# A change to a kernel

A Trainium2 kernel in Tile for eight cores. Each change is traced through the code before it is run; then its result is given, and at the end why.

## The inputs

From the reference program:

~~~python
D_MODEL = 1024
BATCH = 1
SEQ = 2048
DEPTH = 1
CHUNK = 64
QBLK = 128
MIX_WIDTH = D_MODEL
DIFF_QK_DIM = 64
DIFF_V_DIM = 2 * DIFF_QK_DIM
DIFF_HEADS = (MIX_WIDTH // 2) // DIFF_V_DIM
SB_DIM = 64
SB_HEADS = (MIX_WIDTH // 2) // SB_DIM
NUM_BUCKETS = 32
MAX_DISTANCE = 128
D_FF = ((8 * D_MODEL + 3 * 256 - 1) // (3 * 256)) * 256
EPS = 1e-6
DIFF_Q_COLS = DIFF_HEADS * 2 * DIFF_QK_DIM
DIFF_V_COLS = DIFF_HEADS * DIFF_V_DIM
SB_COLS = SB_HEADS * SB_DIM
IN_COLS = 2 * DIFF_Q_COLS + DIFF_V_COLS + 3 * SB_COLS
SPLIT_POINTS = (DIFF_Q_COLS, 2 * DIFF_Q_COLS, 2 * DIFF_Q_COLS + DIFF_V_COLS,
                2 * DIFF_Q_COLS + DIFF_V_COLS + SB_COLS,
                2 * DIFF_Q_COLS + DIFF_V_COLS + 2 * SB_COLS)
kernel_name = "hymba_diffattn_stickbreaking_block"
_drawn_inputs = setup_float32
def setup_float32(seed: int = 0) -> dict:
    key = jax.random.key(0)
    ks = jax.random.split(key, 20)
    f32 = jnp.float32
    def gain(k, shape):
        return 1.0 + 0.05 * jax.random.normal(k, shape, f32)
    return {
        "x": jax.random.normal(ks[0], (BATCH, SEQ, D_MODEL), f32),
        "norm1_w": gain(ks[1], (DEPTH, D_MODEL)),
        "w_in": jax.random.normal(ks[2], (DEPTH, D_MODEL, IN_COLS), f32) * D_MODEL ** -0.5,
        "q_norm_w": gain(ks[3], (DEPTH, DIFF_QK_DIM)),
        "k_norm_w": gain(ks[4], (DEPTH, DIFF_QK_DIM)),
        "lambda_q1": 0.1 * jax.random.normal(ks[5], (DEPTH, DIFF_QK_DIM), f32),
        "lambda_k1": 0.1 * jax.random.normal(ks[6], (DEPTH, DIFF_QK_DIM), f32),
        "lambda_q2": 0.1 * jax.random.normal(ks[7], (DEPTH, DIFF_QK_DIM), f32),
        "lambda_k2": 0.1 * jax.random.normal(ks[8], (DEPTH, DIFF_QK_DIM), f32),
        "diff_out_norm_w": gain(ks[9], (DEPTH, DIFF_V_DIM)),
        "sb_out_norm_w": gain(ks[10], (DEPTH, SB_DIM)),
        "w_out": jax.random.normal(ks[11], (DEPTH, MIX_WIDTH, D_MODEL), f32) * MIX_WIDTH ** -0.5,
        "norm2_w": gain(ks[12], (DEPTH, D_MODEL)),
        "w_gate": jax.random.normal(ks[13], (DEPTH, D_MODEL, D_FF), f32) * D_MODEL ** -0.5,
        "w_up": jax.random.normal(ks[14], (DEPTH, D_MODEL, D_FF), f32) * D_MODEL ** -0.5,
        "w_down": jax.random.normal(ks[15], (DEPTH, D_FF, D_MODEL), f32) * D_FF ** -0.5,
        "rel_bias": 0.5 * jax.random.normal(ks[16], (NUM_BUCKETS, DIFF_HEADS), f32),
    }
def setup_float32(seed=0):
    import zlib
    import numpy as np
    out = dict(_drawn_inputs(seed))
    spreads = {}
    factors = {'lambda_q1': 8.0, 'lambda_k2': 3.289}
    for name, (base, spread) in spreads.items():
        noise = np.random.default_rng([zlib.crc32(name.encode()), seed]).standard_normal(out[name].shape)
        drawn = base * np.exp(spread * noise) if base else spread * noise
        out[name] = __import__('jax').numpy.asarray(drawn.astype(out[name].dtype))
    for name, factor in factors.items():
        out[name] = (out[name] * factor).astype(out[name].dtype)
    return out
def setup_inputs():
    return {k: jnp.asarray(v).astype(jnp.bfloat16) for k, v in setup_float32(0).items()}
~~~

## The kernel

This version passes the check below. Parts that the changes do not touch are left out, as marked.

~~~python
import numpy as np
import concourse.bass as bass
import concourse.tile as tile
from concourse import mybir
from concourse.kernels.custom_comms.mesh import (
    tile_mesh_allgather_device,
    tile_mesh_alltoall_device,
)
AF = mybir.ActivationFunctionType
ALU = mybir.AluOpType
AX = mybir.AxisListType
BF = mybir.dt.bfloat16
F32 = mybir.dt.float32
GROUPS = [list(range(8))]
EPS = 1e-6
NEG = -30000.0
DEBUG = True
def input_shard_spec():
    return {"rel_bias": (None, ("core_a", "core_b"))}
def _bucket(rel):
    nb, max_exact, max_distance = 16, 8, 128
    ret = (rel > 0).astype(np.int64) * nb
    n = np.abs(rel)
    nf = np.maximum(n, 1).astype(np.float32)
    large = max_exact + (
        np.log(nf / np.float32(max_exact))
        / np.float32(np.log(max_distance / max_exact))
        * np.float32(nb - max_exact)
    ).astype(np.int64)
    large = np.minimum(large, nb - 1)
    return ret + np.where(n < max_exact, n, large)
def _constants():
    import ml_dtypes
    bf = ml_dtypes.bfloat16
    ident = np.eye(128, dtype=np.float32)
    rev = ident[:, ::-1]
    p = np.arange(128)
    k = 127 - np.arange(128)
    sbmask = np.where(k[None, :] >= p[:, None], NEG, 0.0)
    cst = np.concatenate([ident, rev, sbmask], axis=1).astype(bf)
    s = np.arange(384)
    onehot = (_bucket(127 - s)[None, :] == np.arange(32)[:, None]).astype(bf)
    comp = np.repeat((np.arange(8) % 2)[:, None], 128, axis=1).astype(np.float32)
    return cst, onehot, comp
class Plan:
    ENGINES = ("PE", "ACT", "DVE", "POOL", "SP", "NONE")
    def __init__(self, slots, t0=0.0):
        self.slots = {k: [t0] * n for k, n in slots.items()}
        self.tasks = []
        self.t0 = t0
        self.holders = {}
    def add(self, eng, cost, fn, deps=(), prio=0.0, acq=(), rel=(), lat=0.0, after=0.0):
        t = {
            "eng": eng, "cost": cost, "fn": fn, "deps": [d for d in deps if d is not None],
            "prio": (prio, len(self.tasks)), "acq": acq, "rel": rel, "lat": lat, "after": after,
            "end": None,
        }
        self.tasks.append(t)
        return t
    def run(self):
        free = {e: self.t0 for e in self.ENGINES}
        pending = list(self.tasks)
        users = {}
        for t in self.tasks:
# ... lines 65 to 68 left out
        while pending:
            best = None
            for e in self.ENGINES:
                cands = []
                for t in pending:
                    if t["eng"] != e or any(d["end"] is None for d in t["deps"]):
                        continue
                    r = max(free[e], t["after"])
                    for d in t["deps"]:
                        same = d["eng"] == e
                        gap = 0.0 if same and e == "PE" else (0.07 if same else 0.2)
                        r = max(r, d["end"] + d["lat"] + gap)
                    ok = True
                    for pool, _ in t["acq"]:
                        if not self.slots[pool]:
                            ok = False
                            break
                        r = max(r, min(self.slots[pool]))
                    if ok:
                        cands.append((r, t))
                if not cands:
                    continue
                te = min(c[0] for c in cands)
                near = [c for c in cands if c[0] <= te + 0.04]
                c = min(near, key=lambda c: c[1]["prio"])
                if best is None or c[0] < best[0]:
                    best = (c[0], c[1], e)
            if best is None:
                for t in pending[:400]:
                    if all(d["end"] is not None for d in t["deps"]):
                        print("STUCK", t["eng"], t["fn"].__qualname__[-60:], t["prio"], t["acq"])
                print("STUCK", self.slots)
            assert best is not None, "no schedulable task"
            start, t, e = best
            for pool, key in t["acq"]:
                s = self.slots[pool]
                s.remove(min(s))
            t["end"] = start + t["cost"]
            if e != "NONE":
                free[e] = t["end"]
            for r in t["rel"]:
                users[r] -= 1
                last[r] = max(last.get(r, 0.0), t["end"])
                if users[r] == 0:
                    self.slots[r[0]].append(last[r] + 0.2)
# ... lines 114 to 118 left out
    def report(self):
        import collections
        nb = int(max(t["end"] for t in self.order) / 10) + 1
        for e in self.ENGINES[:4]:
            h = [0.0] * nb
# ... lines 124 to 128 left out
        for t in self.order:
            n = t["fn"].__qualname__.split("kernel.<locals>.")[-1].split(".")[0] if t["fn"] else "gate"
            a = g.setdefault((n, t["prio"][0]), [1e9, 0])
            a[0] = min(a[0], t["end"] - t["cost"]); a[1] = max(a[1], t["end"])
        for k, v in g.items():
            print("PLAN", k, round(v[0], 1), round(v[1], 1))
def kernel(tc, ins, outs):
# ... lines 136 to 145 left out
    wvec_d = nc.dram_tensor("k_wvec", [1, 384], BF)
    from contextlib import ExitStack
    with ExitStack() as es:
        const = es.enter_context(tc.sbuf_pool(name="const", bufs=1))
        wpool = es.enter_context(tc.sbuf_pool(name="weights", bufs=1))
        pj_cm = tc.sbuf_pool(name="proj", bufs=1, side="right")
        pj = pj_cm.__enter__()
        attn_cm = tc.sbuf_pool(name="attn", bufs=1)
        work_cm = tc.sbuf_pool(name="work", bufs=3)
        small = es.enter_context(tc.sbuf_pool(name="small", bufs=4))
        attn = attn_cm.__enter__()
        work = work_cm.__enter__()
        ps_s = es.enter_context(tc.psum_pool(name="ps_s", bufs=4))
        ps_pd = es.enter_context(tc.psum_pool(name="ps_pd", bufs=1))
        ps_ps = es.enter_context(tc.psum_pool(name="ps_ps", bufs=1))
        ps_d = es.enter_context(tc.psum_pool(name="ps_d", bufs=2))
        xres = [const.tile([128, 1024], BF, name=f"x{h}") for h in range(2)]
        def load_x(h):
            nc.sync.dma_start(
                out=xres[h][:], in_=x[0, bass.ds(pid * 128 + h * 1024, 128), :]
            )
        ET = mybir.EngineType
        ENG = {ET.PE, ET.Activation, ET.DVE, ET.Pool, ET.SP}
# ... lines 169 to 171 left out
        mhalf = const.tile([128, 16], F32, name="mhalf")
        nc.vector.memset(mhalf[:], -0.5)
        warm = const.tile([128, 1], F32, name="warm")
        nc.scalar.activation(warm[:], mhalf[:, 0:1], AF.Tanh)
        cst = const.tile([128, 384], BF, name="cst")
        nc.scalar.dma_start(out=cst[:], in_=cst_d[:, :])
        ident, rev, sbmask = (cst[:, k * 128 : (k + 1) * 128] for k in range(3))
        w1t = pj.tile([128, 8], BF, name="w1t")
        nc.scalar.dma_start(out=w1t[:], in_=ins["norm1_w"][0, :].rearrange("(c p) -> p c", p=128))
        revf = pj.tile([128, 128], F32, name="revf")
        nc.scalar.dma_start(out=revf[:], in_=revf_d[:, :])
        win = pj.tile([128, 8, 448], BF, name="win")
        hd = pid // 2
# ... lines 185 to 192 left out
        ):
            nc.sync.dma_start(
                out=win[:, :, dst : dst + width], in_=wv[:, :, bass.ds(src, width)]
            )
        load_x(1)
        relb = const.tile([32, 1], BF, name="relb")
        nc.sync.dma_start(out=relb[:], in_=ins["rel_bias"][:, :])
        oneh = pj.tile([32, 384], BF, name="oneh")
        nc.sync.dma_start(out=oneh[:], in_=onehot_d[:, :])
        qkw = const.tile([64, 2], BF, name="qkw")
        nc.sync.dma_start(out=qkw[:, 0:1], in_=ins["q_norm_w"][0, :].unsqueeze(1))
        nc.sync.dma_start(out=qkw[:, 1:2], in_=ins["k_norm_w"][0, :].unsqueeze(1))
        lamv = const.tile([128, 4, 64], BF, name="lamv")
        for n, nm in enumerate(("lambda_q1", "lambda_k1", "lambda_q2", "lambda_k2")):
            nc.sync.dma_start(out=lamv[:, n, :], in_=ins[nm][0:1, :].to_broadcast([128, 64]))
        comp = const.tile([128, 1], F32, name="comp")
        nc.sync.dma_start(out=comp[:], in_=comp_d[bass.ds(pid, 1), :].rearrange("o p -> p o"))
        b15 = const.tile([128, 1], BF, name="b15")
        nc.sync.dma_start(out=b15[:], in_=ins["rel_bias"][15:16, :].to_broadcast([128, 1]))
        wsb = const.tile([128, 64], BF, name="wsb")
        nc.sync.dma_start(out=wsb[:], in_=ins["sb_out_norm_w"][0:1, :].to_broadcast([128, 64]))
        wdo = const.tile([128, 128], BF, name="wdo")
        nc.sync.dma_start(out=wdo[:], in_=ins["diff_out_norm_w"][0:1, :].to_broadcast([128, 128]))
        def scale_win(eng, dst, width):
            eng.tensor_tensor(
                out=win[:, :, dst : dst + width], in0=win[:, :, dst : dst + width],
                in1=w1t[:].unsqueeze(2).to_broadcast([128, 8, width]), op=ALU.mult,
            )
        qtd = attn.tile([128, 16, 128], BF, name="qtd")
        qts = attn.tile([128, 16, 128], BF, name="qts")
        ktd = attn.tile([128, 16, 128], BF, name="ktd")
        kt = attn.tile([128, 16, 128], BF, name="kt")
        vt = attn.tile([128, 16, 194], BF, name="vt")
        send = [attn.tile([128, 8, 192], BF, name=f"send{h}") for h in range(2)]
        NF = 3
        fac = [attn.tile([128, 514], F32, name=f"fac{n}") for n in range(NF)]
        nc.vector.memset(qtd[64:128, :, :], 0.0)
        nc.vector.memset(qts[0:64, :, :], 0.0)
        nc.gpsimd.memset(ktd[64:128, :, :], 1.0)
        nc.vector.memset(vt[:, :, 192:193], 1.0)
        for n in range(NF):
            nc.vector.memset(fac[n][:, 0:1], 1.0)
        ones1 = pj.tile([1, 1], F32, name="ones1")
        nc.vector.memset(ones1[:], 1.0)
        pieces = ((0, 0, 4), (0, 4, 8), (1, 0, 8))
        uT = [pj.tile([128, 8, (b - a) * 128], BF, name=f"uT{n}") for n, (h, a, b) in enumerate(pieces)]
        ssall = [pj.tile([1, 8, 128], F32, name=f"ssall{h}") for h in range(2)]
        rcol = const.tile([128, 16], F32, name="rcol")
        ecol = const.tile([128, 16], F32, name="ecol")
        with tc.collective(
            replica_groups=GROUPS, shared_outs=[t[:] for t in uT + ssall], sems=5
        ) as cc:
            def flip(half):
                pt = ps_s.tile([128, 8, 128], BF, name="s")
                for c in range(8):
                    nc.tensor.transpose(
                        pt[:, c, :], xres[half][:, c * 128 : (c + 1) * 128], rev
                    )
                return pt
            def cast(n, mine):
                cc.remote_dma_broadcast_einops(
                    uT[n][:], mine[:].rearrange("p c t -> p (c t)"),
                    remote_sem=cc.sems[n], repeat="R p f -> S p R f",
                )
            def square(half):
                sqj = pj.tile([128, 1024], BF, name="sqj")
                ss = small.tile([128, 1], F32, name="ss1")
                nc.scalar.activation(sqj[:], xres[half][:], AF.Square, accum_out=ss[:])
                return ss
            def row(half, ss):
                prow = ps_d.tile([128, 512], F32, name="pd")
                nc.tensor.matmul(prow[0:1, 0:128], lhsT=ss[:], rhs=revf[:], start=True, stop=True)
                srow = pj.tile([1, 128], F32, name="srow", bufs=2)
                nc.vector.tensor_copy(srow[:], prow[0:1, 0:128])
                cc.remote_dma_broadcast_einops(
                    ssall[half][:], srow[:], remote_sem=cc.sems[3 + half],
                    repeat="R p f -> S p R f",
                )
            mines = [
                pj.tile([128, c1 - c0, 128], BF, name=f"mine{n}")
                for n, (h, c0, c1) in enumerate(pieces)
            ]
            pt = flip(0)
            nc.vector.tensor_copy(mines[0][:], pt[:, 0:4, :])
            nc.scalar.copy(mines[1][:], pt[:, 4:8, :])
            cast(0, mines[0])
            cast(1, mines[1])
            scale_win(nc.vector, 0, 64)
            scale_win(nc.gpsimd, 64, 64)
            scale_win(nc.vector, 128, 64)
            ss = square(0)
            row(0, ss)
            scale_win(nc.gpsimd, 192, 64)
            scale_win(nc.vector, 256, 64)
            scale_win(nc.vector, 320, 128)
            pt = flip(1)
            nc.vector.tensor_copy(mines[2][:, 0:4, :], pt[:, 0:4, :])
            nc.scalar.copy(mines[2][:, 4:8, :], pt[:, 4:8, :])
            cast(2, mines[2])
            ss = square(1)
            row(1, ss)
            for n in range(3):
                cc.wait_inc(cc.sems[n], 16, acquire=[uT[n][:]])
            for half in range(2):
                cc.wait_inc(cc.sems[3 + half], 16, acquire=[ssall[half][:]])
        qkf = const.tile([64, 2], F32, name="qkf")
        wqk = const.tile([64, 1], F32, name="wqk")
        lprod = const.tile([128, 2, 64], F32, name="lprod")
        lsum = const.tile([128, 2], F32, name="lsum")
        lexp = const.tile([128, 2], F32, name="lexp")
        lam1 = const.tile([128, 1], F32, name="lam1")
        coef = const.tile([128, 1], F32, name="coef")
        wdf = const.tile([128, 128], F32, name="wdf")
        wrow = pj.tile([1, 384], BF, name="wrow")
        tb = const.tile([128, 256], BF, name="tb")
        b15f = const.tile([128, 1], F32, name="b15f")
        K = {}
        def k_wqk():
            nc.vector.tensor_copy(qkf[:], qkw[:])
            nc.vector.tensor_scalar(
                out=wqk[:], in0=qkf[:, 0:1], scalar1=qkf[:, 1:2], scalar2=0.125,
                op0=ALU.mult, op1=ALU.mult,
            )
        def k_lam():
            lv = lamv[:].rearrange("p (g t) d -> p g t d", t=2)
            nc.vector.tensor_mul(lprod[:], lv[:, :, 0, :], lv[:, :, 1, :])
            nc.vector.tensor_reduce(out=lsum[:], in_=lprod[:], axis=AX.X, op=ALU.add)
        def k_exp():
            nc.scalar.activation(lexp[:], lsum[:], AF.Exp)
        def k_coef():
            nc.vector.tensor_scalar(
                out=lam1[:], in0=lexp[:, 0:1], scalar1=lexp[:, 1:2], scalar2=1.0 + (0.8 - 0.6),
                op0=ALU.subtract, op1=ALU.add,
            )
            nc.vector.tensor_scalar(
                out=coef[:], in0=lam1[:], scalar1=comp[:], scalar2=-1.0,
                op0=ALU.mult, op1=ALU.mult,
            )
            nc.vector.tensor_scalar(
                out=coef[:], in0=coef[:], scalar1=1.0, scalar2=None, op0=ALU.add
            )
            nc.vector.tensor_scalar(
                out=wdf[:], in0=wdo[:], scalar1=1.0 - (0.8 - 0.6), scalar2=None, op0=ALU.mult
            )
            nc.vector.tensor_copy(b15f[:], b15[:])
        def k_bias():
            K["pw"] = ps_s.tile([128, 512], F32, name="s")
            nc.tensor.matmul(
                K["pw"][0:1, 0:384], lhsT=relb[:], rhs=oneh[:], start=True, stop=True
            )
        def k_row():
            nc.vector.tensor_copy(wrow[:], K["pw"][0:1, 0:384])
        def k_hankel():
            nc.sync.dma_start(out=wvec_d[:, :], in_=wrow[:])
            wap = wvec_d[:, :]
            hank = bass.AP(tensor=wap.tensor, offset=wap.offset, ap=[[1, 128], [1, 256]])
            nc.sync.dma_start(out=tb[:], in_=hank)
        def k_mask():
            nc.vector.memset(tb[0:64, 0:64], NEG)
        RS = {}
        def row_sums(half):
            pc = RS[half] = ps_s.tile([128, 512], F32, name="s")
            for m in range(8):
                nc.tensor.matmul(
                    pc[:, m : m + 1],
                    lhsT=ssall[half][0:1, m, :],
                    rhs=ones1[:], start=True, stop=True,
                )
        def row_ms(half):
            sl = slice(half * 8, half * 8 + 8)
            pc = RS[half]
            ms = RS[half, "m"] = small.tile([128, 8], F32, name="ms_x")
            nc.vector.tensor_scalar(
                out=ms[:], in0=pc[:, 0:8], scalar1=1.0 / 1024, scalar2=EPS,
                op0=ALU.mult, op1=ALU.add,
            )
            nc.vector.tensor_scalar(
                out=ecol[:, sl], in0=ms[:], scalar1=EPS, scalar2=None, op0=ALU.mult
            )
        def row_pow(half):
            sl = slice(half * 8, half * 8 + 8)
            nc.gpsimd.tensor_tensor(
                out=rcol[:, sl], in0=RS[half, "m"][:], in1=mhalf[:, 0:8], op=ALU.pow
            )
        wg = wpool.tile([128, 8, 2816], BF, name="wg")
        wu = wpool.tile([128, 8, 2816], BF, name="wu")
        landed = const.tile([128, 1], BF, name="landed")
        def k_mark():
            K["mark"] = nc.gpsimd.tensor_copy(landed[:], uT[2][:, 7, 1023:1024])
        def k_weights():
            wgv = ins["w_gate"][0].rearrange("(c p) f -> p c f", p=128)
            wuv = ins["w_up"][0].rearrange("(c p) f -> p c f", p=128)
            for q in range(4):
                sl = slice(q * 704, (q + 1) * 704)
                for dst, src in ((wg, wgv), (wu, wuv)):
                    dma = nc.sync.dma_start(out=dst[:, :, sl], in_=src[:, :, sl])
                    tc.add_manual_dep(
                        dma.ins, K["mark"].ins.name,
                        mybir.DependencyInfo(
                            mybir.DependencyClass.Sync, mybir.DependencyReason.DATA
                        ),
                        reason="bulk weights after the gather",
                    )
        head.__exit__(None, None, None)
        pl = Plan(
            {"s": 4, "po": 1, "pv": 1, "pd": 2, "fac": NF, "pb": 3, "a": 3, "at": 3, "e": 3,
             "qkn": 3, "tt": 2, "o": 2, "obd": 2},
            t0=0.0,
        )
        add = pl.add
        def pe(n):
            return n / 1950.0
        def act(n, extra=0.0):
            return n / 1200.0 + 0.06 + extra
        def rms(ss_task, ss, n, width, tag, prio, box, key, eps=EPS):
            def ms():
                t = small.tile([128, width], F32, name="ms_" + tag)
                nc.vector.tensor_scalar(
                    out=t[:], in0=box[ss][:], scalar1=1.0 / n, scalar2=eps,
                    op0=ALU.mult, op1=ALU.add,
                )
                box[key + "m"] = t
            def pw():
                r = small.tile([128, width], F32, name="rs_" + tag)
                nc.gpsimd.tensor_tensor(
                    out=r[:], in0=box[key + "m"][:], in1=mhalf[:, 0:width], op=ALU.pow
                )
                box[key] = r
            a = add("DVE", 0.07, ms, [ss_task], prio)
            return add("POOL", 0.6, pw, [a], prio)
        kready, qready, vready, dready, pj_last = {}, {}, {}, {}, []
        def project(b, prio):
            half, blk = divmod(b, 8)
            if half == 0:
                uv = [uT[c // 4][:, blk, (c % 4) * 128 : (c % 4) * 128 + 128] for c in range(8)]
            else:
                uv = [uT[2][:, blk, c * 128 : c * 128 + 128] for c in range(8)]
            B = {}
            pool, tag = (ps_s, "s") if b in (2, 3) else (ps_d, "pd")
            key = (tag, f"proj{b}")
            def mm(c0):
                def f():
                    if c0 == 0:
                        B["pp"] = pool.tile([128, 512], F32, name=tag)
                    for c in range(c0, c0 + 2):
                        nc.tensor.matmul(
                            B["pp"][:, 0:448], lhsT=uv[c], rhs=win[:, c, :],
                            start=(c == 0), stop=(c == 7),
                        )
                return f
            m = None
            for c0 in (0, 2, 4, 6):
                m = add("PE", pe(896), mm(c0), [m], -2.5 if b < 4 and c0 < 4 else prio,
                        acq=[key] if c0 == 0 else (),
                        after=9.0 if half else (3.0 if c0 > 2 else 0.0))
            def qk():
                return B["pp"][:, 0:256].rearrange("p (g e d) -> p g e d", g=2, e=2)
            def f_sq():
                B["sq"] = small.tile([128, 2, 64], F32, name="sqqk", bufs=2)
                nc.scalar.activation(B["sq"][:], qk()[:, :, 0, :], AF.Square)
            def f_ss():
                B["ss"] = small.tile([128, 2], F32, name="ssqk")
                nc.vector.tensor_reduce(out=B["ss"][:], in_=B["sq"][:], axis=AX.X, op=ALU.add)
            def f_cp():
                B["qkn"] = work.tile([128, 2, 2, 64], BF, name="qkn")
                nc.scalar.activation(
                    B["qkn"][:, :, 1, :], qk()[:, :, 1, :], AF.Copy, scale=rcol[:, b : b + 1]
                )
            def f_v():
                nc.scalar.activation(
                    vt[:, b, 0:192], B["pp"][:, 256:448], AF.Copy, scale=rcol[:, b : b + 1]
                )
            def f_qkn():
                nc.vector.tensor_tensor(
                    out=B["qkn"][:, :, 0, :], in0=qk()[:, :, 0, :],
                    in1=B["r"][:].unsqueeze(2).to_broadcast([128, 2, 64]), op=ALU.mult,
                )
            sq = add("ACT", 0.16, f_sq, [m], prio)
            cp = add("ACT", 0.25, f_cp, [m, rs_task[b // 8]], prio, acq=[("qkn", b)], rel=[key])
            ss = add("DVE", 0.2, f_ss, [sq], prio)
            vready[b] = add("ACT", 0.31, f_v, [m, rs_task[b // 8]], prio, rel=[key])
            r = rms(ss, "ss", 64, 2, "qk", prio, B, "r", ecol[:, b : b + 1])
            qn = add("DVE", 0.2, f_qkn, [r, cp], prio, rel=[key])
            ks = ("s", f"pt{b}")
            def f_t():
                B["pt"] = ps_s.tile([128, 8, 128], BF, name="s")
                nc.tensor.transpose(B["pt"][:, 0, :], B["qkn"][:, 0].rearrange("p e d -> p (e d)"), rev)
                nc.tensor.transpose(B["pt"][:, 1, :], B["qkn"][:, 1].rearrange("p e d -> p (e d)"), ident)
            tr = add("PE", 0.22, f_t, [qn], prio, acq=[ks], rel=[("qkn", b)])
            def f_qd():
                nc.vector.tensor_scalar(
                    out=qtd[0:64, b, :], in0=B["pt"][0:64, 0, :], scalar1=wqk[:], scalar2=None,
                    op0=ALU.mult,
                )
            def f_qs():
                nc.scalar.copy(qts[64:128, b, :], B["pt"][64:128, 0, :])
            def f_k():
                nc.scalar.copy(kt[:, 15 - b, :], B["pt"][:, 1, :])
            def f_kd():
                nc.gpsimd.tensor_copy(ktd[0:64, 15 - b, :], kt[0:64, 15 - b, :])
            qd = add("DVE", 0.19, f_qd, [tr, k1], prio, rel=[ks])
            qs = add("ACT", 0.16, f_qs, [tr], prio, rel=[ks])
            k = add("ACT", 0.16, f_k, [tr], prio, rel=[ks])
            kd = add("POOL", 0.2, f_kd, [k], prio)
            qready[b], kready[b], dready[b] = qs, k, [qd, kd]
            pj_last.append(tr)
        nfac, chain = [0], {}
        sent = {}
        def stick(i, prio):
            half, blk = divmod(i, 8)
            n = i + 1
            B = {}
            prev_scan, prev_key, prev_pv = None, None, None
            for c0 in range(0, n, 4):
                cw = min(4, n - c0)
                prev_scan, prev_key, prev_pv = stick_chunk(
                    i, n, c0, cw, prio, B, prev_scan, prev_key, prev_pv
                )
            def f_sq():
                B["sqo"] = small.tile([128, 64], F32, name="sqo", bufs=2)
                B["sso"] = small.tile([128, 1], F32, name="sso")
                nc.scalar.activation(B["sqo"][:], B["po"][:], AF.Square, accum_out=B["sso"][:])
            def f_cp():
                B["ob"] = small.tile([128, 64], F32, name="ob", bufs=2)
                nc.scalar.copy(B["ob"][:], B["po"][:])
            def f_send():
                nc.vector.scalar_tensor_tensor(
                    out=send[half][:, blk, 128:192], in0=B["ob"][:], scalar=B["r"][:],
                    in1=wsb[:], op0=ALU.mult, op1=ALU.mult,
                )
            sq = add("ACT", 0.2, f_sq, [prev_pv], -3.0, rel=[("po", i)])
            cp = add("ACT", 0.11, f_cp, [prev_pv], -3.0, rel=[("po", i)])
            r = rms(sq, "sso", 64, 1, "so", prio, B, "r")
            sent["s", i] = add("DVE", 0.15, f_send, [r, cp], prio)
        def stick_chunk(i, n, c0, cw, prio, B, prev_scan, prev_key, prev_pv):
            w = cw * 128
            kb = 15 - i + c0
            C = {}
# ... lines 531 to 537 left out
            def f_z():
                z = C["z"] = ps_s.tile([128, 512], F32, name="s")
# ... lines 540 to 554 left out
            def f_th():
                nc.scalar.activation(fb[:, 1 : 1 + w], C["z"][:, 0:w], AF.Tanh, scale=-0.0625)
            def f_f():
                nc.gpsimd.tensor_scalar(
                    out=fb[:, 1 : 1 + w], in0=fb[:, 1 : 1 + w], scalar1=0.5, scalar2=0.5,
                    op0=ALU.mult, op1=ALU.add,
                )
            def f_scan():
                pb = work.tile([128, 514], F32, name="pb")
                init = 1.0 if first else B["pb"][:, 512:513]
                nc.vector.tensor_tensor_scan(
                    out=pb[:, 0 : 1 + w], data0=fb[:, 0 : 1 + w], data1=fb[:, 0 : 1 + w],
                    initial=init, op0=ALU.mult, op1=ALU.bypass,
                )
                B["pb"] = C["pb"] = pb
            def f_sub():
                a = C["a"] = work.tile([128, 512], BF, name="a")
                pb = C["pb"]
                nc.vector.tensor_tensor(
                    out=a[:, 0:w], in0=pb[:, 0:w], in1=pb[:, 1 : 1 + w], op=ALU.subtract
                )
            def f_t():
                pt = C["pt"] = ps_s.tile([128, 8, 128], BF, name="s")
                for t in range(cw):
                    nc.tensor.transpose(pt[:, t, :], C["a"][:, t * 128 : (t + 1) * 128], ident)
            def f_at():
                C["at"] = work.tile([128, 4, 128], BF, name="at")
                nc.scalar.copy(C["at"][:, 0:cw, :], C["pt"][:, 0:cw, :])
            def f_pv():
                if first:
                    B["po"] = ps_ps.tile([128, 64], F32, name="po")
                for t in range(cw):
                    j = i - c0 - t
                    nc.tensor.matmul(
                        B["po"][:], lhsT=C["at"][:, t, :], rhs=vt[:, j, 0:64],
                        start=(first and t == 0), stop=(lastc and t == cw - 1),
                    )
# ... lines 592 to 608 left out
        def diff(i, prio, gate):
            half, blk = divmod(i, 8)
            n = i + 1
            B = {}
            chunks = [[i, i - 1] if i else [i]]
            far = list(range(i - 2, -1, -1))
            chunks += [far[m : m + 4] for m in range(0, len(far), 4)]
            done, pv = 0, None
            for ci, blks in enumerate(chunks):
                pv = diff_chunk(i, n, ci, blks, done, B, prio, pv, gate)
                done += len(blks)
            def f_ob():
                B["ob"] = small.tile([128, 129], F32, name="obd", bufs=2)
                nc.scalar.copy(B["ob"][:], B["pv"][:])
            def f_rl():
                rl = B["rl"] = small.tile([128, 1], F32, name="rl")
                nc.vector.reciprocal(rl[:], B["ob"][:, 128:129])
            def f_send():
                nc.vector.tensor_scalar(
                    out=send[half][:, blk, 0:128], in0=B["ob"][:, 0:128], scalar1=B["rl"][:],
                    scalar2=coef[:], op0=ALU.mult, op1=ALU.mult,
                )
            t = add("ACT", 0.17, f_ob, [pv], -3.0, rel=[("pv", i)], acq=[("obd", i)])
            t = add("DVE", 0.08, f_rl, [t], -3.0)
            sent["d", i] = add("DVE", 0.2, f_send, [t], -3.0, rel=[("obd", i)])
        def diff_chunk(i, n, ci, blks, done, B, prio, prev_pv, gate):
            w = len(blks) * 128
            C = {}
            sk, ek = ("s", f"l{i}_{ci}"), ("e", f"e{i}_{ci}")
            def f_l():
                s = C["s"] = ps_s.tile([128, 512], F32, name="s")
                if ci == 0:
                    nc.tensor.matmul(s[:, 0:w], lhsT=ident, rhs=tb[:, 0:w], start=True, stop=False)
                for t, j in enumerate(blks):
                    nc.tensor.matmul(
                        s[:, t * 128 : (t + 1) * 128], lhsT=ktd[:, 15 - j, :], rhs=qtd[:, i, :],
                        start=(ci > 0), stop=(ci > 0 or t == len(blks) - 1),
                    )
            def f_e():
                e = C["e"] = work.tile([128, 4, 128], BF, name="e")
                ev = e[:].rearrange("p a b -> p (a b)")
                if ci == 0:
                    nc.scalar.activation(ev[:, 0:w], C["s"][:, 0:w], AF.Exp)
                else:
                    nc.scalar.activation(ev[:, 0:w], C["s"][:, 0:w], AF.Exp, bias=b15f[:])
            def f_pv():
                if ci == 0:
                    B["pv"] = ps_pd.tile([128, 129], F32, name="pv")
                for t, j in enumerate(blks):
                    nc.tensor.matmul(
                        B["pv"][:], lhsT=C["e"][:, t, :], rhs=vt[:, j, 64:193],
                        start=(done + t == 0), stop=(done + t == n - 1),
                    )
# ... lines 662 to 670 left out
        L = {}
        h1, hT, u2, htask, hdone = [None] * 2, [None] * 2, [None] * 2, [None] * 2, [[], []]
        def mix(half, prio, arrive):
            B = {}
            def f_yd():
                rv = recv[half]
                yd = B["yd"] = wdp.tile([128, 4, 128], F32, name="yd")
                rr = rv[:, :, 0:128].rearrange("p (h c) d -> p h c d", c=2)
                nc.vector.tensor_add(yd[:], rr[:, :, 0, :], rr[:, :, 1, :])
            def f_sq():
                B["ss"] = small.tile([128, 4], F32, name="yss")
                for h in range(4):
                    sq = small.tile([128, 128], BF, name="ysq", bufs=2)
                    nc.scalar.activation(
                        sq[:], B["yd"][:, h, :], AF.Square, accum_out=B["ss"][:, h : h + 1]
                    )
            def f_msb():
                B["mx"] = wdp.tile([128, 1024], BF, name="mix")
                nc.gpsimd.tensor_copy(
                    B["mx"][:, 512:1024].rearrange("p (r d) -> p r d", r=8),
                    recv[half][:, :, 128:192],
                )
            def f_mh(h):
                def f():
                    nc.vector.scalar_tensor_tensor(
                        out=B["mx"][:, h * 128 : (h + 1) * 128], in0=B["yd"][:, h, :],
                        scalar=B["r"][:, h : h + 1], in1=wdf[:], op0=ALU.mult, op1=ALU.mult,
                    )
                return f
# ... lines 700 to 704 left out
            def f_t(src, key):
                def f():
                    B[key] = ps_d.tile([128, 8, 128], BF, name="pd")
                    for c in range(8):
                        nc.tensor.transpose(
                            B[key][:, c, :], B[src][:, c * 128 : (c + 1) * 128], ident
                        )
                return f
            def f_ev(key, dst, name):
                def f():
                    B[dst] = wdp.tile([128, 8, 128], BF, name=name, bufs=2 if name == "u2" else 1)
                    nc.vector.tensor_copy(B[dst][:], B[key][:])
                return f
# ... lines 718 to 721 left out
            def f_mm(d, c0):
                def f():
                    if c0 == 0:
                        B["pp", d] = ps_d.tile([128, 512], F32, name="pd")
                    for c in range(c0, c0 + 2):
                        nc.tensor.matmul(
                            B["pp", d][:], lhsT=B["mixT"][:, c, :],
                            rhs=L["wo"][:, c, d * 512 : (d + 1) * 512],
                            start=(c == 0), stop=(c == 7),
                        )
                return f
            def f_h(d):
                def f():
                    if d == 0:
                        h1[half] = wdp.tile([128, 1024], F32, name=f"h{half}")
                    nc.vector.tensor_add(
                        h1[half][:, d * 512 : (d + 1) * 512], B["pp", d][:],
                        xres[half][:, d * 512 : (d + 1) * 512],
                    )
                return f
            for d in range(2):
                kd = ("pd", f"wo{half}{d}")
                m = None
                for c0 in (0, 2, 4, 6):
                    m = add("PE", pe(1024), f_mm(d, c0), [ev, m, L["wo_task"]], prio,
                            acq=[kd] if c0 == 0 else ())
                hd_.append(add("DVE", 0.6, f_h(d), [m] + hd_, prio, rel=[kd]))
            def f_sq2():
                B["u"] = wdp.tile([128, 1024], BF, name="mix")
                B["ss2"] = small.tile([128, 1], F32, name="ss1")
                nc.scalar.activation(B["u"][:], h1[half][:], AF.Square, accum_out=B["ss2"][:])
            def f_u():
                nc.vector.scalar_tensor_tensor(
                    out=B["u"][:], in0=h1[half][:], scalar=B["r2"][:], in1=L["w2b"][:],
                    op0=ALU.mult, op1=ALU.mult,
                )
            s2 = add("ACT", 1.03, f_sq2, hd_, prio)
            r2 = rms(s2, "ss2", 1024, 1, "n1", prio, B, "r2")
            uu = add("DVE", 1.2, f_u, [r2], prio)
            k2 = ("pd", f"ut{half}")
            tr2 = add("PE", 0.84, f_t("u", "pt2"), [uu], prio, acq=[k2])
            def f_u2():
                f_ev("pt2", "u2T", "u2")()
                u2[half] = B["u2T"]
                hT[half] = wdp.tile([128, 22, 128], BF, name=f"hT{half}")
            htask[half] = add("DVE", 0.6, f_u2, [tr2], prio, rel=[k2])
        def gateup(half, fg, prio):
            B = {}
            kp = ("pd", f"gu{half}_{fg}")
            def f_mm(q):
                k, t = (0, 0, 2, 2)[q], q % 2
                wt = wg if k == 0 else wu
                def f():
                    if q == 0:
                        B["pp"] = ps_d.tile([128, 4, 128], F32, name="pd")
                    fi = fg * 2 + t
                    for c in range(8):
                        nc.tensor.matmul(
                            B["pp"][:, k + t, :], lhsT=wt[:, c, fi * 128 : (fi + 1) * 128],
                            rhs=u2[half][:, c, :], start=(c == 0), stop=(c == 7),
                        )
                return f
            m = [None]
            for q in range(4):
                m.append(add("PE", pe(1024), f_mm(q), [htask[half], m[-1]], prio,
                             acq=[kp] if q == 0 else ()))
            def f_tt():
                B["tt"] = wdp.tile([128, 2, 128], F32, name="tt", bufs=2)
                nc.scalar.activation(B["tt"][:], B["pp"][:, 0:2, :], AF.Tanh, scale=0.5)
            def f_gg():
                B["gg"] = B["tt"]
                nc.vector.scalar_tensor_tensor(
                    out=B["gg"][:], in0=B["tt"][:], scalar=1.0, in1=B["pp"][:, 0:2, :],
                    op0=ALU.add, op1=ALU.mult,
                )
            def f_h():
                nc.vector.tensor_mul(
                    hT[half][:, fg * 2 : fg * 2 + 2, :], B["gg"][:], B["pp"][:, 2:4, :]
                )
            tt = add("ACT", act(256), f_tt, [m[4]], prio, acq=[("tt", (half, fg))])
            gg = add("DVE", 0.34, f_gg, [tt], prio, )
            hdone[half].append(
                add("DVE", 0.34, f_h, [gg], prio, rel=[("tt", (half, fg)), kp])
            )
        def down(half, d, prio):
            B = {}
            sl = slice(d * 512, (d + 1) * 512)
            ka = ("pd", f"dn{half}_{d}")
            def f_mm(f0):
                def g():
                    if f0 == 0:
                        B["acc"] = ps_d.tile([128, 512], F32, name="pd")
                    for f in (f0, f0 + 1):
                        nc.tensor.matmul(
                            B["acc"][:], lhsT=hT[half][:, f, :], rhs=L["wd"][f // 2][:, f % 2, sl],
                            start=(f == 0), stop=(f == 21),
                        )
                return g
            def f_o():
                o = B["o"] = wdp.tile([128, 512], BF, name="o", bufs=2)
                nc.vector.scalar_tensor_tensor(
                    out=o[:], in0=B["acc"][:], scalar=0.5, in1=h1[half][:, sl],
                    op0=ALU.mult, op1=ALU.add,
                )
            def f_g():
                if "eb" not in L:
                    L["eb"] = wpool.tile([128, 4, 8, 512], BF, name="wg")
                ev = L["eb"][:, half * 2 + d]
                tile_mesh_allgather_device(
                    tc, ev, B["o"][:], "R p f -> S p R f", replica_groups=GROUPS
                )
            def f_s():
                nc.sync.dma_start(
                    out=out[0, half * 1024 : (half + 1) * 1024, sl].rearrange(
                        "(r p) d -> p r d", p=128
                    ),
                    in_=L["eb"][:, half * 2 + d],
                )
            m = None
            for f0 in range(0, 22, 2):
                m = add("PE", pe(1024), f_mm(f0), [m, L["wd_task"]] + hdone[half], prio,
                        acq=[ka] if f0 == 0 else ())
            ok = ("o", (half, d))
            o = add("DVE", 0.62, f_o, [m], prio, acq=[ok], rel=[ka])
            g = add("POOL", 1.0, f_g, [o] + hdone[1], prio, lat=5.0, rel=[ok])
            add("SP", 0.1, f_s, [g], prio)
        k1 = add("DVE", 0.2, k_wqk, (), -2.6, after=2.5)
        k2 = add("DVE", 0.4, k_lam, (), 2.0, after=5.0)
        k3 = add("ACT", 0.1, k_exp, [k2], 2.0)
        k4 = add("DVE", 0.5, k_coef, [k3], 2.0)
        k5 = add("PE", 0.3, k_bias, (), -2.6, acq=[("s", "bias")], after=2.5)
        k6 = add("DVE", 0.47, k_row, [k5], -2.6, rel=[("s", "bias")])
        k7 = add("SP", 3.0, k_hankel, [k6], -2.6, lat=3.0)
        k8 = add("DVE", 0.1, k_mask, [k7], 2.0)
        k9 = add("POOL", 0.1, k_mark, (), -2.6, after=10.0)
        add("SP", 1.0, k_weights, [k9, k7], -2.6)
        rs_task = []
        for h in range(2):
            kr = ("s", f"rs{h}")
            t = add("PE", 0.6, lambda h=h: row_sums(h), (), 4.0 * h - 2.0, acq=[kr], after=2.0 + 6 * h)
            t = add("DVE", 0.2, lambda h=h: row_ms(h), [t], -2.0, rel=[kr])
            rs_task.append(add("POOL", 0.7, lambda h=h: row_pow(h), [t], -2.0))
        for b in range(16):
            project(b, 0.65 * b - 1.5)
        for i in range(16):
            stick(i, float(i))
        gate = add("NONE", 0.0, None, [k8, k4] + [d for b in range(16) for d in dready[b]])
        for i in range(16):
            diff(i, 5.0 + 0.1 * i if i < 8 else 13.0 + 0.3 * (i - 8), gate)
        def f_late():
            pj_cm.__exit__(None, None, None)
            nonlocal wdp
            wdp = es.enter_context(
                tc.sbuf_pool(name="late", bufs=1, side="right", reuse_waits="tile")
            )
            recv.extend(wdp.tile([128, 8, 192], BF, name=f"recv{h}") for h in range(2))
            L["w2b"] = wdp.tile([128, 1024], BF, name="w2b")
            nc.sync.dma_start(
                out=L["w2b"][:], in_=ins["norm2_w"][0:1, :].to_broadcast([128, 1024])
            )
            L["wo"] = wdp.tile([128, 8, 1024], BF, name="wo")
            nc.sync.dma_start(
                out=L["wo"][:], in_=ins["w_out"][0].rearrange("(c p) d -> p c d", p=128)
            )
        wdp, recv = None, []
        L["wo_task"] = add("SP", 0.2, f_late, pj_last, -10.0, lat=10.0)
        def f_a2a(half):
            def f():
                tile_mesh_alltoall_device(tc, recv[half][:], send[half][:], replica_groups=GROUPS)
            return f
        arrive = []
        for half in range(2):
            deps = [sent[k, i] for k in "sd" for i in range(half * 8, half * 8 + 8)]
            arrive.append(
                add("POOL", 1.0, f_a2a(half), deps + [L["wo_task"]], -5.0, lat=4.0)
            )
        def f_fin():
            work_cm.__exit__(None, None, None)
            attn_cm.__exit__(None, None, None)
            fin = es.enter_context(tc.sbuf_pool(name="fin", bufs=1, reuse_waits="tile"))
            L["wd"] = []
            for f in range(11):
                t = fin.tile([128, 2, 1024], BF, name=f"wd{f}")
                nc.sync.dma_start(
                    out=t[:],
                    in_=ins["w_down"][0, f * 256 : (f + 1) * 256, :].rearrange(
# ... lines 908 to 918 left out
        for half in range(2):
            for d in range(2):
                down(half, d, 90.0 + half * 2 + d)
        with tc.manual_schedule(engines=ENG):
            pl.run()
        if DEBUG:
            pl.report()
~~~

## The check

Each version is built for the chip and then run in the instruction-level simulator with its race detector on. The run must end, and the outputs must be finite and agree with the reference within bounds. A version can fail by a data race, a semaphore race, a deadlock, NaN or inf, wrong values, a read of memory that it has not written, or a refusal by the build. The simulator fills memory that was never written with NaN and refuses most reads of bytes that still belong to an earlier tile. Tile gives a tile its slot at its first write; tiles of one tag take their slots in the order in which the code first writes them, while other ready work may be reordered; a deadlock over slots is found when the kernel is built. The race detector takes semaphore waits and drains, with what follows from them, as order. Queue order serves between TensorE's matmuls and transposes, except in the row-tile case below; on another engine it does not order a compute instruction's write after an earlier compute instruction's read, whatever the distance. It also counts as data races, when nothing orders them, two engines on one PSUM bank and 32-partition quadrant, reads included; two matmuls from different row tiles of one tiling mode into one bank and quadrant; and two Pool instructions in which different Q7 cores both read or both write the same 16 partitions, the cores being counted from each operand's start partition. A wait on an engine's compute instruction covers its earlier compute instructions. Most reads of SBUF or PSUM bytes last written under another tensor's name are refused, padding included.

## Change 1, to the kernel above

~~~diff
--- before.py
+++ after.py
@@ -14,6 +14,7 @@
 GROUPS = [list(range(8))]
 EPS = 1e-6
 NEG = -30000.0
+LOGIT_SAFE = 60.0
 DEBUG = True
 def input_shard_spec():
     return {"rel_bias": (None, ("core_a", "core_b"))}
@@ -255,9 +256,9 @@
                     remote_sem=cc.sems[n], repeat="R p f -> S p R f",
                 )
             def square(half):
-                sqj = pj.tile([128, 1024], BF, name="sqj")
+                sqj = kt[:, 8 * half : 8 * half + 8, :].rearrange("p a b -> p (a b)")
                 ss = small.tile([128, 1], F32, name="ss1")
-                nc.scalar.activation(sqj[:], xres[half][:], AF.Square, accum_out=ss[:])
+                nc.scalar.activation(sqj, xres[half][:], AF.Square, accum_out=ss[:])
                 return ss
             def row(half, ss):
                 prow = ps_d.tile([128, 512], F32, name="pd")
@@ -349,6 +350,79 @@
             nc.sync.dma_start(out=tb[:], in_=hank)
         def k_mask():
             nc.vector.memset(tb[0:64, 0:64], NEG)
+        bnd = const.tile([1, 4], F32, name="bnd")
+        flag = const.tile([1, 1], mybir.dt.int32, name="flag")
+        def k_bound_t():
+            K["wt"] = ps_s.tile([128, 512], F32, name="s")
+            nc.tensor.matmul(
+                K["wt"][0:1, 0:64], lhsT=wqk[:], rhs=revf[0:64, 64:128], start=True, stop=True
+            )
+        def k_bound():
+            nc.vector.tensor_reduce(
+                out=bnd[:, 0:1], in_=K["wt"][0:1, 0:64], axis=AX.X, op=ALU.max,
+                apply_absolute_value=True,
+            )
+            nc.vector.tensor_reduce(
+                out=bnd[:, 1:2], in_=wrow[:], axis=AX.X, op=ALU.max, apply_absolute_value=True
+            )
+            nc.vector.tensor_scalar(
+                out=bnd[:, 2:3], in0=bnd[:, 0:1], scalar1=65.0, scalar2=bnd[:, 1:2],
+                op0=ALU.mult, op1=ALU.add,
+            )
+            nc.vector.tensor_scalar(
+                out=bnd[:, 3:4], in0=bnd[:, 2:3], scalar1=LOGIT_SAFE, scalar2=None, op0=ALU.is_le
+            )
+            nc.vector.tensor_scalar(
+                out=flag[:], in0=bnd[:, 3:4], scalar1=-1.0, scalar2=1.0, op0=ALU.mult, op1=ALU.add
+            )
+        cands = attn.tile([128, 16, 5], F32, name="cands")
+        top = attn.tile([128, 16], F32, name="top")
+        rest = attn.tile([128, 1], F32, name="rest")
+        wide = attn.tile([128, 128], BF, name="wide")
+        def row_max(s):
+            nc.vector.memset(wide[:], 0.0)
+            for i in range(16):
+                cand = cands[:, i, :]
+                far = list(range(i - 2, -1, -1))
+                chunks = [[i, i - 1] if i else [i]]
+                chunks += [far[m : m + 4] for m in range(0, len(far), 4)]
+                for ci, blks in enumerate(chunks):
+                    w = len(blks) * 128
+                    if ci == 0:
+                        nc.tensor.matmul(
+                            s[:, 0:w], lhsT=ident, rhs=tb[:, 0:w], start=True, stop=False
+                        )
+                    k0 = 15 - blks[0]
+                    nc.tensor.matmul(
+                        s[:, 0:w], lhsT=qtd[:, i, :], rhs=ktd[:, k0 : k0 + len(blks), :],
+                        start=(ci > 0), stop=True,
+                    )
+                    nc.vector.tensor_reduce(
+                        out=cand[:, ci : ci + 1], in_=s[:, 0:w], axis=AX.X, op=ALU.max
+                    )
+                    if ci:
+                        nc.vector.tensor_scalar(
+                            out=cand[:, ci : ci + 1], in0=cand[:, ci : ci + 1], scalar1=b15f[:],
+                            scalar2=None, op0=ALU.add,
+                        )
+                nc.vector.tensor_reduce(
+                    out=top[:, i : i + 1], in_=cand[:, 0 : len(chunks)], axis=AX.X, op=ALU.max
+                )
+                nc.vector.tensor_scalar(
+                    out=wide[:, 64:65], in0=top[:, i : i + 1], scalar1=-1.0, scalar2=None,
+                    op0=ALU.mult,
+                )
+                nc.vector.tensor_add(rest[:], top[:, i : i + 1], wide[:, 64:65])
+                nc.vector.tensor_scalar(
+                    out=wide[:, 65:66], in0=rest[:], scalar1=-1.0, scalar2=None, op0=ALU.mult
+                )
+                nc.tensor.matmul(s[:, 0:128], lhsT=wide[:], rhs=ident, start=True, stop=True)
+                nc.vector.tensor_copy(qtd[64:66, i, :], s[64:66, 0:128])
+        def guard():
+            s = ps_pd.tile([128, 512], F32, name="pv")
+            unsafe = nc.values_load(flag[0:1, 0:1], min_val=0, max_val=1)
+            with tc.If(unsafe > 0, preferred_fallthrough_block=False):
+                row_max(s)
         RS = {}
         def row_sums(half):
             pc = RS[half] = ps_s.tile([128, 512], F32, name="s")
@@ -865,7 +939,9 @@
             project(b, 0.65 * b - 1.5)
         for i in range(16):
             stick(i, float(i))
-        gate = add("NONE", 0.0, None, [k8, k4] + [d for b in range(16) for d in dready[b]])
+        kb = add("PE", 0.1, k_bound_t, [k1], 2.0, acq=[("s", "bound")], after=6.0)
+        kb = add("DVE", 0.9, k_bound, [kb, k6], 2.0, rel=[("s", "bound")])
+        gate = add("NONE", 0.0, guard, [k8, k4, kb] + [d for b in range(16) for d in dready[b]])
         for i in range(16):
             diff(i, 5.0 + 0.1 * i if i < 8 else 13.0 + 0.3 * (i - 8), gate)
         def f_late():
~~~

### Trace

**1. The hunks.**
- Constant `LOGIT_SAFE = 60.0`.
- `square`: the `sqj` tile (2048 B in `pj`) goes away. The junk output becomes `kt[:, 8*half:8*half+8, :]`, viewed as [128,1024] BF.
- New `const` tiles `bnd` [1,4] F32 and `flag` [1,1] int32.
- New `k_bound_t` (PE, one `"s"` PSUM tile) and `k_bound` (five DVE instructions on partition 0).
- New `attn` tiles `cands` [128,16,5], `top` [128,16], `rest` [128,1], `wide` [128,128]. `row_max` writes `qtd[64:66]`.
- `guard`: a `ps_pd` tile of tag `"pv"`, a `values_load` and a `tc.If`.
- Plan: tasks `kb` (PE), `kb` (DVE), and the gate's function changes from `None` to `guard`, with `kb` added to its deps.

**2. Junk square in `kt`.** Does junk survive into a read? `square(0)` fills blocks 0..7 and `square(1)` blocks 8..15, 8*128 = 1024 elements each, matching `xres[half]`. Later `f_k` writes `kt[:, 15 - b, :]`: b=0 to block 15, b=7 to block 8, b=15 to block 0, so all 16 are overwritten. `f_kd` depends on `k`, so it reads real keys. The stick logits `f_z` are partly left out. Their key blocks run from `kb = 15 - i + c0`, and the per-block `kready` tasks exist for them. Junk and real writes are both ACT and go through one tile, so Tile tracks the write-after-write. The values are finite squares in either case.

**3. SBUF space.** Growth must be weighed against the removed tile. In bytes per partition, rounding to 32:
- `const` 7904, weights 2*45056 = 90112, `small` about 5440.
- `attn`: 16384 + 6208 + 6144 + 3*2080 = 34976.
- `work`: 3*5664 = 16992.
- `pj` with `sqj`: 7168 + 32768 + 8192 + 4096 + 1024 + 512 + 768 + 768 + 64 + 2048 = 57408.

The old total is 212832, against 224 − 16 KiB, about 208 KiB, the usable figure the Trainium skill gives under SBUF. The change adds 320 + 64 + 32 + 256 in `attn` and 64 in `const`, 736 together, and removes 2048. The new total is 211520, so the projection phase fits with more room than before.

**4. The later phase.** `late` sits on the right while `attn` is still open, so 672 more bytes count there too. All its tiles come to 56320, the transposed mix being made with the name `yd` and sharing its slot. With the left side at 156160 this is 212480, within about 208 KiB. After `f_fin`, `attn` is gone. The conditions of `f_fin` are partly left out, but with the 672 bytes counted the sum still fits.

**5. `k_bound_t` operands.** `lhsT=wqk[:]` is [64,1] F32, and `rhs=revf[0:64, 64:128]` is [64,64] F32, both starting at partition 0. Reversal puts a 1 at column 127−p. For p = 0..63 that is columns 127..64, so the slice is a full permutation. The output [1,64] lies in one bank. `row` already multiplies F32 by `revf`. `wqk` is written by `k1`, which is a dep.

**6. Lifetime of `revf` and `wrow`.** Both live in `pj`, which `f_late` closes after `pj_last`; `kb` is not in that list. Can they be read after the close? The PE `kb` has prio 2.0 and `after=6.0`. Half-1 projections start at `after=9.0`, with prio `0.65*b - 1.5` of 3.7 to 8.25, and the last transpose follows 16 projections, each with a DVE and Pool chain. On a backlogged engine the lowest prio wins within 0.04, so both `kb` tasks are placed well before block 15. `k_bound` takes `wrow` after `k6`. The order rests on priorities, but with a wide margin.

**7. `k_bound` values.** Largest |wqk| is about 1.3*0.125 = 0.16, and 65 times that is near 10. The bias maximum is a couple of units. The sum, about 12, is ≤ 60, so `bnd[:,3:4]` = 1 and `flag` = −1 + 1 = 0. An immediate together with a [1,1] F32 pointer scalar is legal on DVE. The one PSUM input, that of the first reduce, is legal, and outputs are fp32 or int32 in SBUF. Columns 0..3 of `bnd` are each written before they are read; same-engine read-after-write needs a semaphore by the VectorE page, and Tile supplies it.

**8. Slots in the plan.** `("s","bound")` is acquired by the PE task and released by the DVE one, so one user balances it. The guard's `"pv"` tile is outside the plan's `pv` count. Could another `pv` holder be live? Only `diff` uses that tag, and its tasks receive `gate`; the lines in `diff_chunk` that attach it are left out. The gate precedes diff work by the printed argument. The [128,512] F32 tile is 2048 B, one bank, and the tag keeps one buffer: banks stay 4+1+1+2 = 8.

**9. `guard` and the branch.** All engines load `flag`, which is written before it through dep `kb`. Emission follows a topological order, so no engine reaches the branch needing an instruction emitted later. That leaves no cycle. Tile treats the `If` body as one unit. With `flag` = 0 the body is skipped, and `qtd[64:128]` stays the memset 0.0, so the logits equal the old ones.

**10. The body, which must still build and be legal.** For i=0: chunks `[[0]]`, w=128, k0=15, one block. For i=7: far 5..0, chunks of 2, 4, 2. For i=15: far has 14 blocks, chunks 2, 4, 4, 4, 2, five of them, matching `cands`' 5. `k0 : k0+len` ends at 16 for j=0, within bounds. w ≤ 512 F32 is one bank. Bias plus logits use start True then False on the same columns, a valid group. The bias tile is Hankel in p+c, and the mask `tb[0:64,0:64]` is symmetric, so swapping queries and keys is consistent. `wide` columns 64 and 65 land on output partitions 64 and 65, copied to `qtd[64:66]`, start 64, against `ktd` ones. `wide`, `cands`, `top` and `rest` are all written before they are read.

**11. PSUM conflicts in the body.** PE and DVE alternate on the one tile `s`, and Tile serializes same-bank pairs within a tensor. Other banks belong to other tiles.

**12. `run` and `report`.** The printed report reads `t["fn"].__qualname__ if t["fn"] else "gate"`, which accepts a function. The call line in `run` is left out; the `NONE` engine is in `ENGINES`.

**13. Weighing.** The riskiest new access is the conditional rewrite of `qtd[64:66]` between projection and diff. It is closed by `gate = add("NONE", 0.0, guard, [k8, k4, kb] + ...)`, by the Tile-tracked `qtd`, and by a flag of 0 on these inputs. Second comes the `pj` lifetime of `revf` and `wrow`, held by priority. What remains is whether the builder takes a branch inside the manual schedule. The forecast is a pass.

Verdict before the run: it passes the check (chance of passing: 73 in 100).

### Result

The version passed the check.

## Why change 1 passed

A near version deadlocked:

~~~text
concourse.bass_interp.DeadlockException: Deadlock detected!
Tile s_1260 (needed by I-1257, BassTileConditionalBlock from kernel.py::428) is waiting for a slot of tag 's' (without tag= or offset=, a tile's tag is its name) of pool 'ps_s' (bufs=4); only 1 of that tag's slots is held (by s_1236), but this control-flow block can't start until as many are free as its body uses.
If the tiles on a line above must be live at the same time, raise bufs= for their tag or give some of them another tag.
Core 0, ins I-1495, InstTensorCopy from kernel.py::595 deadlocked waiting for instruction I-1257, BassTileConditionalBlock from kernel.py::428 to start in instruction I-1495
[cut]
~~~

From that version to this one (the hunks that bear on the fault; one other is left out):

~~~diff
--- before.py
+++ after.py
@@ -385,5 +389,4 @@
                 for ci, blks in enumerate(chunks):
                     w = len(blks) * 128
-                    s = ps_s.tile([128, 512], F32, name="s")
                     if ci == 0:
                         nc.tensor.matmul(
@@ -406,26 +409,19 @@
                     out=top[:, i : i + 1], in_=cand[:, 0 : len(chunks)], axis=AX.X, op=ALU.max
                 )
-            neg = work.tile([128, 2, 16], BF, name="neg", bufs=1)
-            nc.vector.tensor_scalar(
-                out=neg[:, 0, :], in0=top[:], scalar1=-1.0, scalar2=None, op0=ALU.mult
-            )
-            rest = work.tile([128, 16], F32, name="rest", bufs=1)
-            nc.vector.tensor_add(rest[:], top[:], neg[:, 0, :])
-            nc.vector.tensor_scalar(
-                out=neg[:, 1, :], in0=rest[:], scalar1=-1.0, scalar2=None, op0=ALU.mult
-            )
-            pt = ps_s.tile([128, 8, 128], BF, name="s")
-            nc.tensor.transpose(pt[0:32, 0, :], neg[:].rearrange("p g i -> p (g i)"), ident)
-            rows = work.tile([32, 128], BF, name="rows", bufs=1)
-            nc.vector.tensor_copy(rows[:], pt[0:32, 0, :])
-            for g in range(2):
-                nc.sync.dma_start(
-                    out=qtd[64 + g : 65 + g, :, :],
-                    in_=rows[g * 16 : g * 16 + 16, :].unsqueeze(0),
-                )
+                nc.vector.tensor_scalar(
+                    out=wide[:, 64:65], in0=top[:, i : i + 1], scalar1=-1.0, scalar2=None,
+                    op0=ALU.mult,
+                )
+                nc.vector.tensor_add(rest[:], top[:, i : i + 1], wide[:, 64:65])
+                nc.vector.tensor_scalar(
+                    out=wide[:, 65:66], in0=rest[:], scalar1=-1.0, scalar2=None, op0=ALU.mult
+                )
+                nc.tensor.matmul(s[:, 0:128], lhsT=wide[:], rhs=ident, start=True, stop=True)
+                nc.vector.tensor_copy(qtd[64:66, i, :], s[64:66, 0:128])
         def guard():
+            s = ps_pd.tile([128, 512], F32, name="pv")
             unsafe = nc.values_load(flag[0:1, 0:1], min_val=0, max_val=1)
             with tc.If(unsafe > 0, preferred_fallthrough_block=False):
-                row_max()
+                row_max(s)
         RS = {}
         def row_sums(half):
~~~

The riskiest place is the conditional block, because Tile treats it as one unit. The near version took its PSUM inside the block: `s = ps_s.tile([128, 512], F32, name="s")` per chunk, plus `pt` of the same tag. Its message says that the block "can't start until as many are free as its body uses". One slot of `ps_s` was still held by `s_1236`, so the `BassTileConditionalBlock` waited. An `InstTensorCopy` waited in turn for that block to start. What the copy would have freed, and which instruction would have released `s_1236`, is not shown.

This version takes no `"s"` slot in the body. `row_max(s)` gets its single PSUM tile from `s = ps_pd.tile([128, 512], F32, name="pv")` in `guard`. Its first write is still inside the `If`, and Tile gives the slot there, but the tag is one that otherwise only `diff` uses, behind the gate. `cands`, `top`, `rest` and `wide` are `attn` tiles made once, each on a tag of its own that nothing else holds. The block therefore asks for no free `"s"` slot while stick and projection tiles hold some. The rule comes from the message.

On these inputs the flag should be 0 by the bound's size, so the body is probably skipped and its arithmetic not run.

On a chip. No chip run of this version is shown, and a pass in the simulator leaves that open.

The trace in hindsight. The forecast was right, but by an incomplete cause: steps 8 and 9 carry it, and neither names the rule that a block needs its body's slots free at start. Step 9's "That leaves no cycle" rested on emission order alone, which the near version shows is not enough; the conclusion holds because the body takes no `"s"` slot, and step 8's argument that no other `pv` holder is live covers the one PSUM slot that it does take. Five chunks at i=15, eight banks, and 736 bytes added against 2048 removed all agree. Step 9's flag of 0 rests on estimated sizes. Steps 2, 4, 8 and 12 lean on left-out lines, and step 6 on plan priorities. The pass settles the doubt in step 13 about a branch inside the manual schedule, and the lifetimes in step 6 for this schedule.

To carry over. When a Tile conditional block is added among work that rotates PSUM slots, check which tiles its body writes first, wherever their `tile()` call stands: the block cannot start until as many slots of the tag are free as its body uses, so a holder whose release must come after the block deadlocks the build if it leaves fewer free.
